# A change to a kernel

A Trainium2 kernel in Tile. Each change is traced through the code before it is run; then its result is given, and at the end why.

## The inputs

From the reference program:

~~~python
D_MODEL = 2048
BATCH = 1
SEQ = 1024
DEPTH = 2
POOL_WIDTH = D_MODEL // 2
POOL_WINDOWS = (2, 4, 8, 16)
POOL_GROUP = POOL_WIDTH // len(POOL_WINDOWS)
DIFF_WIDTH = D_MODEL // 2
DIFF_HEAD_DIM = 64
DIFF_HEADS = DIFF_WIDTH // (2 * DIFF_HEAD_DIM)
AB_WIDTH = POOL_WIDTH + DIFF_WIDTH
AB_IN = POOL_WIDTH + 3 * DIFF_WIDTH + AB_WIDTH
FOURIER_WIDTH = D_MODEL
FOURIER_GROUPS = 4
FOURIER_GROUP = FOURIER_WIDTH // FOURIER_GROUPS
C_IN = 2 * FOURIER_WIDTH
Q_BLOCK = 128
NORM_EPS = 1e-6
N_AB_LAYERS = (DEPTH + 1) // 2
N_C_LAYERS = DEPTH // 2
kernel_name = "hybrid_pool_diffattn_fourier_encoder"
_first_inputs = setup_inputs
~~~

The reference program's inputs, by name, type and shape:

~~~text
x: float32 [1, 1024, 2048]
c: float32 [1, 2048]
norm_w: float32 [2, 2048]
ada_w: float32 [2, 2048, 6144]
ada_b: float32 [2, 6144]
w_in_ab: float32 [1, 2048, 6144]
w_pool: float32 [1, 4, 256, 256]
pool_scale: float32 [1, 1024]
q_norm_w: float32 [1, 64]
k_norm_w: float32 [1, 64]
lambda_q1: float32 [1, 64]
lambda_k1: float32 [1, 64]
lambda_q2: float32 [1, 64]
lambda_k2: float32 [1, 64]
subln_w: float32 [1, 128]
w_out_ab: float32 [1, 2048, 2048]
w_in_c: float32 [1, 2048, 4096]
w_fourier: float32 [1, 4, 512, 512]
w_out_c: float32 [1, 2048, 2048]
~~~

## The kernel

This version passes the check below. Parts that the changes do not touch are left out, as marked.

~~~python
from contextlib import ExitStack
import numpy as np
import concourse.bass as bass
import concourse.tile as tile
from concourse import mybir
from concourse.masks import make_identity
from concourse._compat import with_exitstack
F32 = mybir.dt.float32
F32R = mybir.dt.float32r
I32 = mybir.dt.int32
AF = mybir.ActivationFunctionType
ALU = mybir.AluOpType
PSUM = bass.MemoryType.PSUM
DRAM = bass.MemoryType.DRAM
D = 2048
S = 1024
KT = 16
BESIDE = 13
HEADS = 8
EPS = 1e-6
WINDOWS = (2, 4, 8, 16)
LAMBDA_INIT = 0.8 - 0.6
NP = 516
SEG = 258
AB_START = (32, 33, 0, 1)
AB_ORDER = (1, 34, 35, 2, 3, 36, 37, 4, 5, 38, 39, 6, 7) + tuple(
    t for j in range(8) for t in (8 + j, 16 + j, 24 + j)) + tuple(range(40, 48))
C_C, C_NW, C_AB, C_PS, C_QW, C_KW, C_SUB, C_LAM = 0, 16, 48, 144, 152, 153, 154, 155
N_COLS = 159
@with_exitstack
def encoder_trunk_kernel(ctx, tc, xT, cols, ada_ss, ada_rest, ab_start, ab_rest, w_pool, ab_out,
# ... lines 32 to 35 left out
    P = 128
    def finish(**t):
        for n in t:
            if dbg and n in dbg:
                nc.sync.dma_start(dbg[n], t[n])
    dr = ctx.enter_context(tc.tile_pool(name="dr", bufs=1, space=DRAM))
    def scratch(name, shape):
        return dr.tile(shape, F32, name=name, tag=name)
# ... lines 44 to 47 left out
    v_d = scratch("v_d", [HEADS, P, 2, S])
    gb_d = scratch("gb_d", [HEADS, P, S])
    xp_d = scratch("xp_d", [KT, P, S])
# ... lines 51 to 58 left out
    cst = ctx.enter_context(tc.tile_pool(name="cst", bufs=1))
    def const(name, shape, dt=F32):
        return cst.tile(shape, dt, name=name, tag=name)
# ... lines 62 to 65 left out
    ident = const("ident", [P, P])
# ... lines 67 to 78 left out
    scale = [const(f"scale{i}", [P, KT]) for i in range(2)]
    gate = [const(f"gate{i}", [P, KT]) for i in range(2)]
# ... lines 81 to 83 left out
    nc.vector.reciprocal(out=cact, in_=cact)
# ... lines 85 to 92 left out
    neglam = const("neglam", [P, 1])
    wp = ctx.enter_context(tc.tile_pool(name="wp", bufs=3))
    py = ctx.enter_context(tc.tile_pool(name="py", bufs=16))
    def split(src, hi, lo, eng):
        nc.scalar.copy(hi, src)
        eng.tensor_tensor(out=lo, in0=src, in1=hi.bitcast(F32), op=ALU.subtract)
    def split_w(src, eng):
        n = src.shape[-1]
        wh = wp.tile([P, NP], F32R, name="wh", tag="wh")
        wl = wp.tile([P, NP], F32R, name="wl", tag="wl")
        split(src, wh[:, :n], wl[:, :n], eng)
        return wh, wl
    def load_w(src, eng=None):
        raw = wp.tile([P, 2, 512], F32, name="raw", tag="raw")
        nc.sync.dma_start(raw, src)
        for u in range(2):
            yield split_w(raw[:, u], eng or nc.gpsimd)
    H0, H1 = slice(0, 512), slice(512, 1024)
    def mm_k(ps, w, a, first, last, halves=(H0, H1)):
        for n, (i, j) in enumerate(((0, 0), (0, 1), (1, 0))):
            for hs in halves:
                nc.tensor.matmul(ps[:, hs], lhsT=w[i], rhs=a[j][:, hs],
                                 start=(first and n == 0), stop=(last and n == 2))
    def cols_of(w, j):
        return [p[:, 128 * j:128 * j + 128] for p in w]
    def start_tiles(ps, src, act, halves=((H0, H1),) * 4):
        for kc in range(KT // 2):
            for u, w in enumerate(load_w(src[kc])):
                k = 2 * kc + u
                a = act(k)
                for m in range(4):
                    mm_k(ps[m], cols_of(w, m), a, k == 0, k == KT - 1, halves[m])
    def m_tile(ps, chunks, act, halves=(H0, H1), first=True, last=True):
        k, k_n = 0, 8 * len(chunks)
        for src in chunks:
            for w in load_w(src):
                for j in range(4):
                    mm_k(ps, cols_of(w, j), act[k], first and k == 0, last and k == k_n - 1, halves)
                    k += 1
    def rsqrt_mean(pool, sums, n, tag="t"):
        r0 = pool.tile([P, S], F32, name="r0", tag=tag)
        nc.scalar.activation(r0, sums, AF.Ln, bias=eps_c, scale=1.0 / n)
        nc.scalar.activation(r0, r0, AF.Exp, scale=-0.5)
        w = pool.tile([P, S], F32, name="w", tag=tag)
        nc.scalar.activation(w, r0, AF.Square)
        nc.vector.scalar_tensor_tensor(out=w, in0=sums, scalar=n * EPS, in1=w,
                                       op0=ALU.add, op1=ALU.mult)
        nc.vector.tensor_scalar(out=w, in0=w, scalar1=-0.5 / n, scalar2=1.5,
                                op0=ALU.mult, op1=ALU.add)
        nc.vector.tensor_tensor(out=r0, in0=r0, in1=w, op=ALU.mult)
        return r0
    def ada_chunk(acc, w, kc):
        for u in range(2):
            k = 2 * kc + u
            if k == 0:
                nc.vector.tensor_scalar(out=acc, in0=w[:, u], scalar1=cact[:, 0:1], scalar2=None,
                                        op0=ALU.mult)
            else:
                nc.vector.scalar_tensor_tensor(out=acc, in0=w[:, u], scalar=cact[:, k:k + 1],
                                               in1=acc, op0=ALU.mult, op1=ALU.add)
    def column(pst, acc, j, n):
        for b in range(n):
            nc.tensor.matmul(pst[:, j + b:j + b + 1], lhsT=acc[:, 128 * b:128 * b + 128],
                             rhs=ones[:, 0:1], start=True, stop=True)
    def set_shift(i, k, n, pst):
        o = C_AB + 48 * i + k
        nc.vector.tensor_tensor(out=shift[i][:, k:k + n], in0=pst, in1=col[:, o:o + n], op=ALU.add)
    def set_scale(i, k, n, pst):
        o = C_AB + 48 * i + 16 + k
        s = scale[i][:, k:k + n]
        nc.vector.tensor_tensor(out=s, in0=pst, in1=col[:, o:o + n], op=ALU.add)
        nc.vector.scalar_tensor_tensor(out=s, in0=s, scalar=1.0,
                                       in1=col[:, C_NW + 16 * i + k:C_NW + 16 * i + k + n],
                                       op0=ALU.add, op1=ALU.mult)
    def set_gate(i, k, n, pst):
        o = C_AB + 48 * i + 32 + k
        nc.vector.tensor_tensor(out=gate[i][:, k:k + n], in0=pst, in1=col[:, o:o + n], op=ALU.add)
    px = ExitStack()
    pz = px.enter_context(tc.tile_pool(name="pz", bufs=16, reuse_waits="tile"))
    st, psx = ExitStack(), ExitStack()
    psp = psx.enter_context(tc.tile_pool(name="ps0", bufs=3, space=PSUM))
    sp = st.enter_context(tc.tile_pool(name="start", bufs=3))
    ps = psp.tile([P, S], F32, name="ps", tag="ps")
    xs = []
    for k in range(KT):
        x = pz.tile([P, S], F32, name="x", tag="z")
        nc.sync.dma_start(x, xT[k])
        xs.append(x)
        sq = sp.tile([P, S], F32, name="sq", tag="t")
        nc.scalar.activation(sq, x, AF.Square)
        for hs in (H0, H1):
# ... lines 184 to 189 left out
    ps = psp.tile([P, 512], F32, name="col", tag="col", bufs=1)
# ... lines 191 to 195 left out
    def make_h(k, x, hf, i, pool, tag, eng):
        nc.vector.tensor_tensor(out=hf, in0=x, in1=rstd, op=ALU.mult)
        nc.vector.tensor_scalar(out=hf, in0=hf, scalar1=scale[i][:, k:k + 1],
                                scalar2=shift[i][:, k:k + 1], op0=ALU.mult, op1=ALU.add)
        hh = pool.tile([P, S], F32R, name="hh", tag=tag)
        hl = pool.tile([P, S], F32R, name="hl", tag=tag)
        split(hf, hh, hl, eng)
        hs_r[k] = (hh, hl)
    acc_ps = [psp.tile([P, S], F32, name="ps", tag="ps") for _ in range(3)]
    acc_ps.append(psp.tile([P, 512], F32, name="psh", tag="psh", bufs=1))
    def h_of(k):
        if hs_r[k] is None:
            G = k // 2
            acc = sp.tile([P, 512], F32, name="acc", tag="acc", bufs=2)
            for kc in range(8):
                w = sp.tile([P, 2, 512], F32, name="w", tag="ada", bufs=6)
                nc.sync.dma_start(w, ada_ss[G, kc])
                ada_chunk(acc, w, kc)
            pst = psp.tile([P, 512], F32, name="col", tag="col", bufs=1)
# ... lines 215 to 217 left out
            for kk in (2 * G, 2 * G + 1):
                hf = sp.tile([P, S], F32, name="hf", tag="t")
                make_h(kk, xs[kk], hf, 0, *((py, "y") if kk < 8 else (pz, "z")), nc.gpsimd)
        return hs_r[k]
    start_tiles(acc_ps, ab_start, h_of, ((H0, H1),) * 3 + ((H0,),))
    st.close()
    wk = px.enter_context(tc.tile_pool(name="wk1", bufs=4, reuse_waits="tile"))
    def ada_work():
        for G in range(16):
            acc = wk.tile([P, 512], F32, name="acc", tag="acc", bufs=1)
            for kc in range(8):
                w = wk.tile([P, 2, 512], F32, name="adaw", tag="ada", bufs=2)
                nc.sync.dma_start(w, ada_rest[G, kc])
                ada_chunk(acc, w, kc)
                if kc % 3 == 2:
                    yield
            pst = psp.tile([P, S], F32, name="aux", tag="aux")
            column(pst, acc, 0, 4)
            part, k = G // 4, 4 * (G % 4)
            ((lambda *a: set_gate(0, *a)), (lambda *a: set_shift(1, *a)),
             (lambda *a: set_scale(1, *a)), (lambda *a: set_gate(1, *a)))[part](k, 4, pst[:, 0:4])
            yield
    pooled = {}
    def open_u(ps, half=None):
        u = wk.tile([P, 1040], F32, name="u", tag="t")
        nc.vector.memset(u[:, 0:8], 0.0)
        nc.vector.memset(u[:, 1032:1040], 0.0)
        nc.scalar.copy(u[:, 8:8 + ps.shape[-1]], ps)
        return u
    def evac_u(t, u):
        g, w = t // 2, WINDOWS[t // 2]
        s2 = wk.tile([P, 1040], F32, name="s2", tag="s2", bufs=1)
        nc.gpsimd.tensor_tensor(out=s2[:, 1:1039], in0=u[:, 0:1038], in1=u[:, 1:1039], op=ALU.add)
        win = s2
        if w >= 4:
            s4 = wk.tile([P, 1040], F32, name="s4", tag="t")
            nc.vector.tensor_tensor(out=s4[:, 2:1038], in0=s2[:, 1:1037], in1=s2[:, 3:1039], op=ALU.add)
            win = s4
        if w >= 8:
            nc.gpsimd.tensor_tensor(out=s2[:, 4:1036], in0=s4[:, 2:1034], in1=s4[:, 6:1038], op=ALU.add)
            win = s2
        if w >= 16:
            nc.vector.tensor_tensor(out=s4[:, 8:1032], in0=s2[:, 4:1028], in1=s2[:, 12:1036], op=ALU.add)
            win = s4
        p = wk.tile([P, S], F32, name="p", tag="t")
# ... lines 263 to 269 left out
        ph = wk.tile([P, S], F32R, name="ph", tag="sh", bufs=2)
        pl = wk.tile([P, S], F32R, name="pl", tag="sl", bufs=2)
        split(p, ph, pl, nc.gpsimd)
        pooled[t] = (ph, pl)
        if t % 2:
            raw = wk.tile([P, 512], F32, name="rp", tag="ada", bufs=2)
            nc.sync.dma_start(raw, w_pool[g])
            w = [wk.tile([P, 512], F32R, name=f"wpl{i}", tag=f"wpl{i}", bufs=1) for i in range(2)]
            split(raw, *w, nc.gpsimd)
            for d in range(2):
                y = wk.tile([P, S], F32, name="ga", tag="t")
                nc.sync.dma_start(y, ga_d[2 * g + d])
                po = psp.tile([P, S], F32, name="aux", tag="aux")
                for k in range(2):
                    mm_k(po, cols_of(w, 2 * k + d), pooled[t - 1 + k], k == 0, k == 1)
                c = C_PS + 2 * g + d
                nc.vector.scalar_tensor_tensor(out=y, in0=po, scalar=col[:, c:c + 1], in1=y,
                                               op0=ALU.mult, op1=ALU.mult)
                nc.sync.dma_start(ya_d[2 * g + d], y)
    def evac_qk(ps, w_col, store):
        sq = wk.tile([P, S], F32, name="sq", tag="t")
        nc.scalar.activation(sq, ps, AF.Square)
        sh = wk.tile([P, S], F32R, name="sh", tag="sh", bufs=2)
        sl = wk.tile([P, S], F32R, name="sl", tag="sl", bufs=2)
        split(sq, sh, sl, nc.vector)
        pn = psp.tile([P, S], F32, name="aux", tag="aux")
        for n, part in enumerate((sh, sl)):
            for hs in (H0, H1):
                nc.tensor.matmul(pn[:, hs], lhsT=blk_r, rhs=part[:, hs], start=(n == 0), stop=(n == 1))
        r = rsqrt_mean(wk, pn, 64)
        nc.vector.scalar_tensor_tensor(out=r, in0=ps, scalar=w_col, in1=r, op0=ALU.mult, op1=ALU.mult)
        sh = wk.tile([P, S], F32R, name="sh", tag="sh", bufs=2)
        sl = wk.tile([P, S], F32R, name="sl", tag="sl", bufs=2)
        split(r, sh, sl, nc.gpsimd)
        store(sh.bitcast(F32), sl.bitcast(F32))
    def store_q(h):
        def f(hi, lo):
            for j in range(2):
                for n, part in enumerate((hi, lo)):
                    for r in range(2):
                        nc.sync.dma_start(
                            q_d[h, :, 64 * r:64 * r + 64, 2 * j + n].rearrange("a p c -> p a c"),
                            part[64 * j:64 * j + 64].rearrange("p (a c) -> p a c", a=4))
        return f
    def store_k(h):
        def f(hi, lo):
            for j in range(2):
                for n, part in enumerate((hi, lo)):
                    nc.sync.dma_start(k_d[h, 64 * n:64 * n + 64, j], part[64 * j:64 * j + 64])
        return f
    def evac_v(h, ps):
        v = wk.tile([P, S], F32, name="v", tag="t")
        nc.scalar.copy(v, ps)
        pv = psp.tile([P, S], F32, name="aux", tag="aux")
        for t in range(8):
            nc.tensor.transpose(pv[:, 128 * t:128 * t + 128], v[:, 128 * t:128 * t + 128], ident)
        sh = wk.tile([P, S], F32R, name="sh", tag="sh", bufs=2)
        sl = wk.tile([P, S], F32R, name="sl", tag="sl", bufs=2)
        split(pv, sh, sl, nc.vector)
        nc.sync.dma_start(v_d[h, :, 0], sh.bitcast(F32))
        nc.sync.dma_start(v_d[h, :, 1], sl.bitcast(F32))
    def evac(t, ps):
        if t < 8:
# ... lines 333 to 339 left out
        else:
            y = wk.tile([P, S], F32, name="sg", tag="t")
            nc.scalar.activation(y, ps, AF.Silu)
            nc.sync.dma_start(ga_d[t - 32] if t < 40 else gb_d[t - 40], y)
    for t, ps in zip(AB_START[:3], acc_ps):
        evac(t, ps)
# ... lines 346 to 348 left out
    psp = psx.enter_context(tc.tile_pool(name="ps1", bufs=2, space=PSUM, reuse_waits="tile"))
    ada_it = ada_work()
    for n, t in enumerate(AB_ORDER):
        ps = psp.tile([P, S], F32, name="ps", tag="ps")
        if n == 0:
            m_tile(ps, [ab_rest[n, 0], ab_rest[n, 1]], hs_r, (H1,))
            nc.scalar.copy(u1[:, 520:1032], ps[:, H1])
            evac_u(t, u1)
        else:
            m_tile(ps, [ab_rest[n, 0], ab_rest[n, 1]], hs_r)
            evac(t, ps)
        next(ada_it, None)
        if n % 2:
            next(ada_it, None)
    for _ in ada_it:
        pass
    px.close()
    psx.close()
    if stop <= 1:
        return finish(ya=ya_d, q=q_d, k=k_d, v=v_d, gb=gb_d, gate0=gate[0], gate1=gate[1],
                    shift0=shift[0], shift1=shift[1], scale0=scale[0], scale1=scale[1], neglam=neglam)
    px = ExitStack()
    pb = px.enter_context(tc.tile_pool(name="att2", bufs=2, reuse_waits="tile"))
    pd = px.enter_context(tc.tile_pool(name="att0", bufs=2, reuse_waits="tile"))
    pa = px.enter_context(tc.tile_pool(name="att1", bufs=2, reuse_waits="tile"))
    psx = ExitStack()
    psa = psx.enter_context(tc.tile_pool(name="ps2", bufs=1, space=PSUM, reuse_waits="tile"))
    def load_y(keep, ktag, pool, src, tag, eng=None):
        t = pool.tile([P, S], F32, name="yt", tag=tag)
        nc.sync.dma_start(t, src)
        yh = keep.tile([P, S], F32R, name="yh", tag=ktag)
        yl = keep.tile([P, S], F32R, name="yl", tag=ktag)
        split(t, yh, yl, eng or nc.gpsimd)
        return yh, yl
    def out_a():
        for m in range(BESIDE):
            w2 = list(load_w(ab_out[m, 0]))
            x = pd.tile([P, S], F32, name="xo", tag="xo", bufs=1)
            nc.sync.dma_start(x, xT[m])
            for hs in (H0, H1):
                po = psa.tile([P, 512], F32, name="po", tag="po", bufs=1)
                for k in range(8):
                    w = cols_of(w2[k // 4], k % 4)
                    for n, (i, j) in enumerate(((0, 0), (0, 1), (1, 0))):
                        nc.tensor.matmul(po, lhsT=w[i], rhs=ya[k][j][:, hs],
                                         start=(k == 0 and n == 0), stop=(k == 7 and n == 2))
                    if k == 7:
                        nc.vector.scalar_tensor_tensor(out=x[:, hs], in0=po, scalar=gate[0][:, m:m + 1],
                                                       in1=x[:, hs], op0=ALU.mult, op1=ALU.add)
                    yield
            nc.sync.dma_start(xp_d[m], x)
    def softmaxes(h, t, q, kk, tq):
        off = 896 - 128 * t
        sm = pa.tile([P, 8], F32, name="sm", tag="sm", bufs=6)
        s = []
        for j in range(2):
            pq = psa.tile([P, S], F32, name="pq", tag="pq", bufs=2)
            for n in range(2):
                for hs in (H0, H1):
                    nc.tensor.matmul(pq[:, hs], lhsT=q[:, 2 * j + n, 128 * tq:128 * tq + 128],
                                     rhs=kk[j][:, hs], start=(n == 0), stop=(n == 1))
            e = pb.tile([P, S], F32, name=f"s{j}", tag=f"s{j}", bufs=3 - j)
            nc.vector.tensor_tensor_reduce(out=e, in0=pq, in1=dist[:, off:off + S], scale=-2.0 ** -(h + 1),
                                           scalar=3.0e38, op0=ALU.add, op1=ALU.min,
                                           accum_out=sm[:, j:j + 1])
            nc.scalar.activation(e, e, AF.Exp, bias=sm[:, j:j + 1], scale=-1.0,
                                 accum_out=sm[:, 2 + j:3 + j])
            s.append(e)
        nc.vector.reciprocal(out=sm[:, 4:6], in_=sm[:, 2:4])
        nc.vector.tensor_tensor(out=sm[:, 6:7], in0=sm[:, 5:6], in1=neglam, op=ALU.mult)
        nc.gpsimd.tensor_scalar(out=s[0], in0=s[0], scalar1=sm[:, 4:5], scalar2=None, op0=ALU.mult)
        nc.vector.scalar_tensor_tensor(out=s[0], in0=s[1], scalar=sm[:, 6:7], in1=s[0],
                                       op0=ALU.mult, op1=ALU.add)
        return s[0]
    def head_load(h):
        kk = []
        for j in range(2):
            kk.append(pa.tile([P, S], F32R, name="k", tag="k", bufs=3))
            nc.gpsimd.dma_start(kk[j], k_d[h, :, j])
        return kk
    def q_load(h, pr):
        q = pa.tile([P, 4, 256], F32R, name="q", tag="q")
        nc.gpsimd.dma_start(q, q_d[h, pr])
        return q
    def turn(a, tq, th, tl):
        qs = slice(128 * tq, 128 * tq + 128)
        for b in range(2):
            pt = psa.tile([P, 4, P], F32, name="pt", tag="pt", bufs=2)
            for i in range(4):
                kt = 4 * b + i
                nc.tensor.transpose(pt[:, i], a[:, 128 * kt:128 * kt + 128], ident)
            split(pt, th[:, 4 * b:4 * b + 4, qs], tl[:, 4 * b:4 * b + 4, qs], nc.vector)
    def values(v, th, tl, oc, pr):
        po = psa.tile([P, 256], F32, name="pav", tag="pav", bufs=1)
        for kt in range(8):
            vs = slice(128 * kt, 128 * kt + 128)
            for n, (w, a) in enumerate(((0, th), (0, tl), (1, th))):
                nc.tensor.matmul(po, lhsT=v[w][:, vs], rhs=a[:, kt],
                                 start=(kt == 0 and n == 0), stop=(kt == 7 and n == 2))
        nc.vector.tensor_scalar(out=oc[:, 256 * pr:256 * pr + 256], in0=po, scalar1=2.0 ** 64,
                                scalar2=-2.0 ** 64, op0=ALU.min, op1=ALU.max)
    def head_norm(h, oc):
        sq = pd.tile([P, S], F32, name="sqo", tag="g", bufs=1)
        nc.scalar.activation(sq, oc, AF.Square, scale=2.0 ** -32)
        th = pb.tile([P, S], F32R, name="sqh", tag="nh", bufs=1)
        tl = pb.tile([P, S], F32R, name="sql", tag="nl", bufs=1)
        split(sq, th, tl, nc.gpsimd)
        yield
        pst = psa.tile([P, 512], F32, name="pst", tag="pav", bufs=1)
        for t in range(8):
            for n, part in enumerate((th, tl)):
                nc.tensor.matmul(pst[:, 2 * t:2 * t + 2], lhsT=part[:, 128 * t:128 * t + 128],
                                 rhs=ones_r[:, 0:2], start=(n == 0), stop=(n == 1))
        ms = pst[:, 0:16].rearrange("p (t o) -> p t o", o=2)[:, :, 0]
        z = pa.tile([P, 6, 8], F32, name="z8", tag="z8", bufs=1)
        zi = pa.tile([P, 8], I32, name="zi", tag="zi", bufs=1)
        nc.vector.tensor_scalar(out=z[:, 0], in0=ms, scalar1=1.0 / 128, scalar2=EPS * 2.0 ** -64,
                                op0=ALU.mult, op1=ALU.add)
        nc.vector.tensor_scalar(out=z[:, 1], in0=ms, scalar1=2.0 ** 64, scalar2=2.0 ** -32,
                                op0=ALU.is_lt, op1=ALU.mult)
        nc.vector.tensor_scalar(out=zi, in0=z[:, 0].bitcast(I32), scalar1=1, scalar2=None,
                                op0=ALU.logical_shift_right)
        nc.vector.tensor_scalar(out=zi, in0=zi, scalar1=-1, scalar2=0x5f3759df, op0=ALU.mult, op1=ALU.add)
        nc.vector.tensor_scalar(out=z[:, 2], in0=z[:, 0], scalar1=-0.5, scalar2=None, op0=ALU.mult)
        y = zi.bitcast(F32)
        for it in range(4):
            nc.vector.tensor_tensor(out=z[:, 3], in0=z[:, 2], in1=y, op=ALU.mult)
            nc.vector.tensor_tensor(out=z[:, 3], in0=z[:, 3], in1=y, op=ALU.mult)
            nc.vector.scalar_tensor_tensor(out=z[:, 4], in0=z[:, 3], scalar=1.5, in1=y,
                                           op0=ALU.add, op1=ALU.mult)
            y = z[:, 4]
        nc.vector.tensor_tensor(out=z[:, 4], in0=z[:, 4], in1=z[:, 1], op=ALU.mult)
        zh = pa.tile([P, 8], F32R, name="zh", tag="zh", bufs=1)
        nc.vector.tensor_copy(zh, z[:, 4])
        nc.vector.tensor_tensor(out=z[:, 5], in0=z[:, 4], in1=zh.bitcast(F32), op=ALU.subtract)
        dh = pb.tile([P, 8, P], F32R, name="dh", tag="nh", bufs=1)
        dl = pb.tile([P, 8, P], F32R, name="dl", tag="nl", bufs=1)
        for dst, r in ((dh, zh.bitcast(F32)), (dl, z[:, 5])):
            nc.gpsimd.tensor_tensor(out=dst,
                                    in0=ident.rearrange("p (o n) -> p o n", o=1).broadcast_to([P, 8, P]),
                                    in1=r.rearrange("p (t o) -> p t o", o=1).broadcast_to([P, 8, P]),
                                    op=ALU.mult)
        yield
        g = pd.tile([P, S], F32, name="g", tag="g", bufs=1)
        nc.sync.dma_start(g, gb_d[h])
        nc.gpsimd.tensor_tensor(out=g, in0=oc, in1=g, op=ALU.mult)
        for b, hs in enumerate((H0, H1)):
            pr = psa.tile([P, 512], F32, name="pr", tag="pav", bufs=1)
            nc.tensor.matmul(pr, lhsT=ones_r, rhs=dh[:, 4 * b:4 * b + 4], start=True, stop=False)
            nc.tensor.matmul(pr, lhsT=ones_r, rhs=dl[:, 4 * b:4 * b + 4], start=False, stop=True)
            nc.scalar.activation(oc[:, hs], pr, AF.Identity, scale=subw)
        nc.gpsimd.tensor_tensor(out=oc, in0=oc, in1=g, op=ALU.mult)
        nc.sync.dma_start(yb_d[h], oc)
        yield
    st8 = {}
    def finish_tile(u):
        h, t = divmod(u, 8)
        pr, tq = divmod(t, 2)
        if t == 0:
            st8["v"] = [pb.tile([P, S], F32R, name="v", tag="v", bufs=3) for _ in range(2)]
            for n in range(2):
                nc.gpsimd.dma_start(st8["v"][n], v_d[h, :, n])
            st8["oc"] = pd.tile([P, S], F32, name="oc", tag="t")
        if tq == 0:
            st8["th"] = pb.tile([P, 8, 256], F32R, name="th", tag="th")
            st8["tl"] = pb.tile([P, 8, 256], F32R, name="tl", tag="tl")
        turn(st8.pop("a"), tq, st8["th"], st8["tl"])
        if tq == 1:
            values(st8["v"], st8["th"], st8["tl"], st8["oc"], pr)
        if "norm" in st8:
            if next(st8["norm"], 1):
                del st8["norm"]
        if t == 7:
            st8["norm"] = head_norm(h, st8["oc"])
            next(st8["norm"])
    kk = head_load(0)
    q = q_load(0, 0)
    dist = pa.tile([P, 1920], F32, name="dist", tag="dist", bufs=1)
    nc.sync.dma_start(dist, t_dist)
    ya = [load_y(py, "y", pd, ya_d[k], "t", nc.gpsimd if k % 2 else nc.vector) for k in range(8)]
    beside, done = out_a(), 0
    for u in range(8 * HEADS + 1):
        if u < 8 * HEADS:
            h, t = divmod(u, 8)
            if t == 0 and h:
                kk = head_load(h)
            if t % 2 == 0 and u:
                q = q_load(h, t // 2)
            a = softmaxes(h, t, q, kk, t % 2)
        if u:
            finish_tile(u - 1)
        st8["a"] = a
        while done < 16 * BESIDE * (u + 1) // (8 * HEADS):
            next(beside, None)
            done += 1
    for _ in beside:
        pass
    for _ in st8["norm"]:
        pass
    px.close()
    psx.close()
    if stop <= 2:
        return finish(yb=yb_d, xp=xp_d)
    px = ExitStack()
    pz = px.enter_context(tc.tile_pool(name="pz2", bufs=16, reuse_waits="tile"))
    wk = px.enter_context(tc.tile_pool(name="wk3", bufs=4, reuse_waits="tile"))
    psx = ExitStack()
    psp = psx.enter_context(tc.tile_pool(name="ps3", bufs=3, space=PSUM, reuse_waits="tile"))
    yb = [load_y(pz, "z", wk, yb_d[k], "t") for k in range(8)]
    pss = psp.tile([P, S], F32, name="pss", tag="aux", bufs=1)
    full = {m: psp.tile([P, S], F32, name="ps", tag="ps") for m in range(BESIDE, KT)}
    for m in full:
        m_tile(full[m], [ab_out[m, 0]], ya, last=False)
    for i, m in enumerate(list(range(BESIDE, KT)) + list(range(BESIDE))):
        x = wk.tile([P, S], F32, name="x1", tag="t")
        nc.sync.dma_start(x, xp_d[m] if m < BESIDE else xT[m])
        if m < BESIDE:
            ps = psp.tile([P, S], F32, name="ps", tag="ps")
            m_tile(ps, [ab_out[m, 1]], yb)
        else:
            ps = full[m]
            m_tile(ps, [ab_out[m, 1]], yb, first=False)
        nc.vector.scalar_tensor_tensor(out=x, in0=ps, scalar=gate[0][:, m:m + 1], in1=x,
                                       op0=ALU.mult, op1=ALU.add)
        nc.sync.dma_start(x1_d[m], x)
        sq = wk.tile([P, S], F32, name="sq", tag="t")
        nc.scalar.activation(sq, x, AF.Square)
        sh = wk.tile([P, S], F32R, name="sh", tag="sh", bufs=2)
        sl = wk.tile([P, S], F32R, name="sl", tag="sl", bufs=2)
        split(sq, sh, sl, nc.vector)
        for n, part in enumerate((sh, sl)):
            for hs in (H0, H1):
                nc.tensor.matmul(pss[:, hs], lhsT=ones_r, rhs=part[:, hs],
                                 start=(i == 0 and n == 0), stop=(i == KT - 1 and n == 1))
    rstd = rsqrt_mean(wk, pss, D)
    def table(src, name):
        raw = wp.tile([P, 2, 256], F32, name="raw", tag="raw")
        nc.sync.dma_start(raw, src)
        hi = wk.tile([P, 2, 256], F32R, name=name + "h", tag=name + "h", bufs=1)
        lo = wk.tile([P, 2, 256], F32R, name=name + "l", tag=name + "l", bufs=1)
        split(raw, hi, lo, nc.vector)
        return hi, lo
    cosc = table(t_cosc[:, :, 0:256], "cc")
    altc = table(t_cosc[:, :, 256:512], "ca")
    sinc = table(t_sinc, "sc")
    alt = wk.tile([P, 8], F32, name="alt", tag="alt", bufs=1)
    nc.sync.dma_start(alt, t_alt)
    def channel_dft(g):
        mid = wk.tile([P, 512], F32, name="mid", tag="mid", bufs=1)
        nc.sync.dma_start(mid, w4mid[g:g + 1, :].broadcast_to([P, 512]))
        ra = wp.tile([P, 2, 512], F32, name="ra", tag="raw")
        nc.sync.dma_start(ra, w4ab[g, 0])
        rb = wp.tile([P, 2, 512], F32, name="rb", tag="raw")
        nc.sync.dma_start(rb, w4ab[g, 1])
        for par in range(2):
            f = wk.tile([P, 2, 512], F32, name="f", tag="t")
            nc.vector.tensor_tensor(out=f, in0=ra, in1=rb, op=ALU.add if par == 0 else ALU.subtract)
            w2 = [wk.tile([P, 2, 512], F32R, name=n, tag=n, bufs=2) for n in ("sh", "sl")]
            split(f, *w2, nc.vector)
            tabs = [(cosc if par == 0 else sinc, slice(128 * c, 128 * c + 128)) for c in range(2)]
            if par == 0:
                tabs.append((altc, slice(127 - g, 255 - g)))
            pm = psp.tile([P, 2, 512], F32, name="pm", tag="aux", bufs=1)
            for c, (tab, cs) in enumerate(tabs):
                if c == 2:
                    pm = psp.tile([P, 2, 512], F32, name="pm", tag="aux", bufs=1)
                for k in range(2):
                    for n, (i, j) in enumerate(((0, 0), (0, 1), (1, 0))):
                        nc.tensor.matmul(pm[:, c % 2], lhsT=tab[i][:, k, cs], rhs=w2[j][:, k],
                                         start=(k == 0 and n == 0), stop=(k == 1 and n == 2))
                if c == 0:
                    continue
                nb = 2 if c == 1 else 1
                m = wk.tile([P, 2, 512], F32, name="m", tag="t")[:, 0:nb]
                if par == 0:
                    a = alt[:, 4:5] if c == 1 else alt[:, g:g + 1]
                    for b in range(nb):
                        nc.vector.scalar_tensor_tensor(out=m[:, b], in0=mid, scalar=a, in1=pm[:, b],
                                                       op0=ALU.mult, op1=ALU.add)
                else:
                    nc.vector.tensor_copy(m, pm)
                sh = wk.tile([P, 2, 512], F32R, name="sh", tag="sh", bufs=2)[:, 0:nb]
                sl = wk.tile([P, 2, 512], F32R, name="sl", tag="sl", bufs=2)[:, 0:nb]
                split(m, sh, sl, nc.vector)
                dst = m1_d[g, par] if c == 1 else m1x_d[g].rearrange("p (h o) n -> p h o n", o=1)
                nc.sync.dma_start(dst[:, 0], sh.bitcast(F32))
                nc.sync.dma_start(dst[:, 1], sl.bitcast(F32))
    hs_r = [None] * KT
    mid_h = const("mid_h", [P, KT])
    def h1_of(k):
        if hs_r[k] is None:
            hf = wk.tile([P, S], F32, name="hf", tag="t")
            nc.sync.dma_start(hf, x1_d[k])
            make_h(k, hf, hf, 1, *((py, "y") if k < 8 else (pz, "z")), nc.vector)
            eo = wk.tile([P, S], F32, name="eo", tag="t")
            nc.gpsimd.tensor_tensor(out=eo[:, 1:512], in0=hf[:, 1:512], in1=hf[:, 1023:512:-1], op=ALU.add)
            nc.gpsimd.tensor_tensor(out=eo[:, 513:1024], in0=hf[:, 1:512], in1=hf[:, 1023:512:-1],
                                    op=ALU.subtract)
            nc.vector.tensor_copy(eo[:, 0:1024:512], hf[:, 0:1].broadcast_to([P, 2]))
            nc.vector.tensor_copy(mid_h[:, k:k + 1], hf[:, 512:513])
            nc.sync.dma_start(heo_d[k], eo)
        return hs_r[k]
    def evac_g(m, ps):
        y = wk.tile([P, S], F32, name="sg", tag="t")
        nc.scalar.activation(y, ps, AF.Silu)
        nc.sync.dma_start(sg_d[m], y)
    acc_ps = [psp.tile([P, S], F32, name="ps", tag="ps") for _ in range(3)]
    acc_ps.append(psp.tile([P, S], F32, name="ps3", tag="aux", bufs=1))
    start_tiles(acc_ps, c_start, h1_of)
    for m, ps in enumerate(acc_ps):
        evac_g(m, ps)
    for m in range(4, KT):
        if m in (6, 8, 10, 12):
            channel_dft(m // 2 - 3)
        ps = psp.tile([P, S], F32, name="ps", tag="ps")
# ... lines 664 to 667 left out
    if stop <= 4:
        return finish(x1=x1_d, sg=sg_d, heo=heo_d, m1=m1_d, m1x=m1x_d, mid_h=mid_h)
    px = ExitStack()
    p5 = px.enter_context(tc.tile_pool(name="p5", bufs=2, reuse_waits="tile"))
    psx = ExitStack()
    ps5 = psx.enter_context(tc.tile_pool(name="ps5", bufs=2, space=PSUM, reuse_waits="tile"))
    altp_f = p5.tile([P, NP], F32, name="altp_f", tag="t2", bufs=3)
    nc.sync.dma_start(altp_f, t_altp)
    altp = p5.tile([P, NP], F32R, name="altp", tag="altp", bufs=1)
    nc.vector.tensor_copy(altp, altp_f)
    x256 = [p5.tile([P, 4, P], F32R, name=f"x256{n}", tag=f"x256{n}", bufs=1) for n in range(2)]
    x512 = [p5.tile([P, P], F32R, name=f"x512{n}", tag=f"x512{n}", bufs=1) for n in range(2)]
    for z in x256:
        for s in range(4):
            nc.vector.tensor_scalar(out=z[:, s], in0=ident, scalar1=0.0, scalar2=None, op0=ALU.mult)
    for z in x512:
        nc.vector.tensor_scalar(out=z, in0=ident, scalar1=0.0, scalar2=None, op0=ALU.mult)
    y1 = []
    for par in range(2):
        nw = SEG if par == 0 else 256
        segs = ((0, 0, 258), (1, 258, 516)) if par == 0 else ((0, 0, 512),)
        hx = []
        for i in range(8):
            raw = wp.tile([P, 2, 512], F32, name="hraw", tag="raw")
            nc.sync.dma_start(raw, heo_d[2 * i:2 * i + 2, :, 512 * par:512 * par + 512].rearrange("k p s -> p k s"))
            hh = py.tile([P, 2, 512], F32R, name="hh", tag="y")
            hl = py.tile([P, 2, 512], F32R, name="hl", tag="y")
            split(raw, hh, hl, nc.vector)
            hx.append((hh, hl))
        us, ends = [], []
        for g in range(4):
            pu = [ps5.tile([P, 512], F32, name=f"pu{s}", tag=f"pu{s}", bufs=1) for s in range(4)]
            if par == 0:
                acc = p5.tile([P, SEG], F32, name="acc5", tag="acc5", bufs=1)
            for i in range(8):
                raw = wp.tile([P, 2, 2, SEG], F32, name="uraw", tag="raw")
                nc.sync.dma_start(raw, c_u[g, i])
                f = p5.tile([P, 2, SEG], F32, name="uf", tag="uf")
                nc.vector.tensor_tensor(out=f[:, :, :nw], in0=raw[:, :, 0, :nw], in1=raw[:, :, 1, :nw],
                                        op=ALU.add if par == 0 else ALU.subtract)
                fh = wp.tile([P, 2, SEG], F32R, name="ufh", tag="wh")
                fl = wp.tile([P, 2, SEG], F32R, name="ufl", tag="wl")
                split(f[:, :, :nw], fh[:, :, :nw], fl[:, :, :nw], nc.gpsimd)
                hh, hl = hx[i]
                for s, u in ([(s, u) for s in range(4) for u in range(2)] if i == 7 else
                             [(s, u) for u in range(2) for s in range(4)]):
                    k = 2 * i + u
                    ss = slice(128 * s, 128 * s + 128)
                    for n, (w, a) in enumerate(((hh, fh), (hh, fl), (hl, fh))):
                        nc.tensor.matmul(pu[s][:, :nw], lhsT=w[:, u, ss], rhs=a[:, u, :nw],
                                         start=(k == 0 and n == 0), stop=(k == KT - 1 and n == 2))
                for u in range(2):
                    k = 2 * i + u
# ... lines 721 to 726 left out
            uh = p5.tile([P, 4, SEG], F32R, name="uh", tag="uh", bufs=4)
            ul = p5.tile([P, 4, SEG], F32R, name="ul", tag="ul", bufs=4)
# ... lines 729 to 731 left out
            if par == 0:
                eh = p5.tile([P, SEG], F32R, name="eh", tag="eh", bufs=4)
                el = p5.tile([P, SEG], F32R, name="el", tag="el", bufs=4)
# ... lines 735 to 740 left out
        tb = [p5.tile([P, 4, NP], F32R, name=f"tb{n}", tag=f"tb{n}", bufs=1) for n in range(2)]
        for s in range(4):
            raw = p5.tile([P, NP], F32, name="traw", tag="t2", bufs=3)
            nc.sync.dma_start(raw[:, :tabw], (t_cosp if par == 0 else t_sinp)[s])
            split(raw[:, :tabw], tb[0][:, s, :tabw], tb[1][:, s, :tabw], nc.gpsimd)
        def positions(stat, end, name, bufs):
            pp = ps5.tile([P, 2, 512], F32, name="pp", tag="pp")
# ... lines 748 to 758 left out
            ah = p5.tile([P, NP], F32R, name="ah", tag=name + "h", bufs=bufs)
            al = p5.tile([P, NP], F32R, name="al", tag=name + "l", bufs=bufs)
# ... lines 761 to 768 left out
        for g in range(4):
            parts = []
            for c in range(2):
                m1 = p5.tile([P, 2, 512], F32R, name="m1", tag="m1", bufs=3)
# ... lines 773 to 777 left out
            if par == 0:
                m1x = p5.tile([P, 2, 512], F32R, name="m1x", tag="m1x", bufs=1)
                nc.gpsimd.dma_start(m1x, m1x_d[g])
                parts.append((lambda w, ds: m1x[:, w, ds], a256))
            for d in range(4):
                kd = 4 * g + d
                ds = slice(128 * d, 128 * d + 128)
                pp = ps5.tile([P, 2, 512], F32, name="pp", tag="pp")
# ... lines 786 to 791 left out
                if par == 0:
                    yt = p5.tile([P, NP], F32, name="yt", tag="t2", bufs=3)
# ... lines 794 to 796 left out
                ye = p5.tile([P, NP], F32, name="ye", tag="t2", bufs=3)
                nc.sync.dma_start(ye, yae_d[kd])
                sg = p5.tile([P, S], F32, name="sg", tag="sg")
                nc.sync.dma_start(sg, sg_d[kd])
                dn = p5.tile([P, NP], F32, name="dn", tag="t2", bufs=3)
# ... lines 802 to 807 left out
                if kd < 8:
                    yh = py.tile([P, S], F32R, name="yh", tag="y")
                    yl = py.tile([P, S], F32R, name="yl", tag="y")
# ... lines 811 to 819 left out
    p6 = px.enter_context(tc.tile_pool(name="p6", bufs=16, reuse_waits="tile"))
    psx = ExitStack()
    psp = psx.enter_context(tc.tile_pool(name="ps6", bufs=4, space=PSUM, reuse_waits="tile"))
    for kd in range(8, KT):
        yt = p6.tile([P, S], F32, name="yt", tag="t", bufs=4)
        nc.sync.dma_start(yt, yc_d[kd])
        yh = p6.tile([P, S], F32R, name="yh", tag="y")
        yl = p6.tile([P, S], F32R, name="yl", tag="y")
        split(yt, yh, yl, nc.vector)
        y1.append((yh, yl))
    def evac_o(m, ps):
        x = p6.tile([P, S], F32, name="x", tag="t", bufs=4)
        nc.sync.dma_start(x, x1_d[m])
        nc.vector.scalar_tensor_tensor(out=x, in0=ps, scalar=gate[1][:, m:m + 1], in1=x,
                                       op0=ALU.mult, op1=ALU.add)
        nc.sync.dma_start(out[m], x)
    acc_ps = [psp.tile([P, S], F32, name="ps", tag="ps") for _ in range(4)]
# ... lines 837 to 839 left out
    for m in range(4, KT):
        ps = psp.tile([P, S], F32, name="ps", tag="ps")
# ... lines 842 to 845 left out
def _tiles(w, order):
    w = w.reshape(2, 8, 128, -1, 128)[:, :, :, list(order)]
    return np.ascontiguousarray(w.transpose(3, 0, 2, 1, 4)).reshape(len(order), 2, 128, 2, 512)
def _start(w, order):
    w = w.reshape(8, 2, 128, -1, 128)[:, :, :, list(order)].reshape(8, 2, 128, 512)
    return np.ascontiguousarray(w.transpose(0, 2, 1, 3))
def _columns(v):
    return np.asarray(v).reshape(-1, 128).T
# ... lines 854 to 862 left out
    dist = -np.abs(p[:, None] - (np.arange(1920)[None] - 896)).astype(f)
# ... lines 864 to 877 left out
    live = (k <= 512)
# ... lines 879 to 926 left out
NAMES = ("xT", "cols", "ada_ss", "ada_rest", "ab_start", "ab_rest", "w_pool", "ab_out", "c_start", "c_gate",
         "c_u", "w4ab", "w4mid", "o_start", "c_out", "t_edge", "t_dist", "t_cosc", "t_sinc", "t_alt", "t_cosp",
         "t_sinp", "t_altp")
def kernel(**inputs):
    import concourse.bacc as _bacc
    from concourse.bass_utils import run_bass_kernel_spmd as _run
    arrays = layouts(**inputs)
    nc = _bacc.Bacc("TRN2", target_bir_lowering=False, num_devices=1)
    args = [nc.dram_tensor(n + "_in", arrays[n].shape, F32, kind="ExternalInput").ap() for n in NAMES]
    out = nc.dram_tensor("outT", (KT, 128, S), F32, kind="ExternalOutput").ap()
    with tile.TileContext(nc) as tc:
        encoder_trunk_kernel(tc, *args, out)
    r = _run(nc, [{n + "_in": arrays[n] for n in NAMES}], core_ids=[0])
    return np.ascontiguousarray(r.results[0]["outT"].reshape(D, S).T).reshape(1, S, D)
~~~

## The check

Each version is built for the chip and then run in the instruction-level simulator with its race detector on. The run must end, and the outputs must be finite and agree with the reference within bounds. A version can fail by a data race, a semaphore race, a deadlock, NaN or inf, wrong values, a read of memory that it has not written, or a refusal by the build. The simulator fills memory that was never written with NaN and refuses most reads of bytes that still belong to an earlier tile. Tile gives a tile its slot at its first write; tiles of one tag take their slots in the order in which the code first writes them, while other ready work may be reordered; a deadlock over slots is found when the kernel is built. The race detector takes semaphore waits and drains, with what follows from them, as order. Queue order serves between TensorE's matmuls and transposes, except in the row-tile case below; on another engine it does not order a compute instruction's write after an earlier compute instruction's read, whatever the distance. It also counts as data races, when nothing orders them, two engines on one PSUM bank and 32-partition quadrant, reads included; two matmuls from different row tiles of one tiling mode into one bank and quadrant; and two Pool instructions in which different Q7 cores both read or both write the same 16 partitions, the cores being counted from each operand's start partition. A wait on an engine's compute instruction covers its earlier compute instructions. Most reads of SBUF or PSUM bytes last written under another tensor's name are refused, padding included.

## Change 1, to the kernel above

~~~diff
--- before.py
+++ after.py
@@ -392,34 +392,33 @@
                     for n, (i, j) in enumerate(((0, 0), (0, 1), (1, 0))):
                         nc.tensor.matmul(po, lhsT=w[i], rhs=ya[k][j][:, hs],
                                          start=(k == 0 and n == 0), stop=(k == 7 and n == 2))
-                    if k == 7:
-                        nc.vector.scalar_tensor_tensor(out=x[:, hs], in0=po, scalar=gate[0][:, m:m + 1],
-                                                       in1=x[:, hs], op0=ALU.mult, op1=ALU.add)
-                    yield
-            nc.sync.dma_start(xp_d[m], x)
-    def softmaxes(h, t, q, kk, tq):
-        off = 896 - 128 * t
-        sm = pa.tile([P, 8], F32, name="sm", tag="sm", bufs=6)
-        s = []
-        for j in range(2):
-            pq = psa.tile([P, S], F32, name="pq", tag="pq", bufs=2)
-            for n in range(2):
-                for hs in (H0, H1):
-                    nc.tensor.matmul(pq[:, hs], lhsT=q[:, 2 * j + n, 128 * tq:128 * tq + 128],
-                                     rhs=kk[j][:, hs], start=(n == 0), stop=(n == 1))
-            e = pb.tile([P, S], F32, name=f"s{j}", tag=f"s{j}", bufs=3 - j)
-            nc.vector.tensor_tensor_reduce(out=e, in0=pq, in1=dist[:, off:off + S], scale=-2.0 ** -(h + 1),
-                                           scalar=3.0e38, op0=ALU.add, op1=ALU.min,
-                                           accum_out=sm[:, j:j + 1])
-            nc.scalar.activation(e, e, AF.Exp, bias=sm[:, j:j + 1], scale=-1.0,
-                                 accum_out=sm[:, 2 + j:3 + j])
-            s.append(e)
-        nc.vector.reciprocal(out=sm[:, 4:6], in_=sm[:, 2:4])
-        nc.vector.tensor_tensor(out=sm[:, 6:7], in0=sm[:, 5:6], in1=neglam, op=ALU.mult)
-        nc.gpsimd.tensor_scalar(out=s[0], in0=s[0], scalar1=sm[:, 4:5], scalar2=None, op0=ALU.mult)
-        nc.vector.scalar_tensor_tensor(out=s[0], in0=s[1], scalar=sm[:, 6:7], in1=s[0],
-                                       op0=ALU.mult, op1=ALU.add)
-        return s[0]
+                        if k == 7 and n == 2:
+                            nc.vector.scalar_tensor_tensor(out=x[:, hs], in0=po, scalar=gate[0][:, m:m + 1],
+                                                           in1=x[:, hs], op0=ALU.mult, op1=ALU.add)
+                            if hs is H1:
+                                nc.sync.dma_start(xp_d[m], x)
+                        yield
+    def scores(unit, j):
+        off = 896 - 128 * unit["t"]
+        tq, sm = unit["t"] % 2, unit["sm"]
+        pq = psa.tile([P, S], F32, name="pq", tag="pq", bufs=2)
+        for n in range(2):
+            for hs in (H0, H1):
+                nc.tensor.matmul(pq[:, hs], lhsT=unit["q"][:, 2 * j + n, 128 * tq:128 * tq + 128],
+                                 rhs=unit["k"][j][:, hs], start=(n == 0), stop=(n == 1))
+        e = pb.tile([P, S], F32, name=f"s{j}", tag=f"s{j}", bufs=3 - j)
+        nc.vector.tensor_tensor_reduce(out=e, in0=pq, in1=dist[:, off:off + S],
+                                       scale=-2.0 ** -(unit["h"] + 1), scalar=3.0e38, op0=ALU.add,
+                                       op1=ALU.min, accum_out=sm[:, j:j + 1])
+        nc.scalar.activation(e, e, AF.Exp, bias=sm[:, j:j + 1], scale=-1.0, accum_out=sm[:, 2 + j:3 + j])
+        unit["s"].append(e)
+        if j:
+            s = unit["s"]
+            nc.vector.reciprocal(out=sm[:, 4:6], in_=sm[:, 2:4])
+            nc.vector.tensor_tensor(out=sm[:, 6:7], in0=sm[:, 5:6], in1=neglam, op=ALU.mult)
+            nc.scalar.activation(s[0], s[0], AF.Identity, scale=sm[:, 4:5])
+            nc.vector.scalar_tensor_tensor(out=s[0], in0=s[1], scalar=sm[:, 6:7], in1=s[0],
+                                           op0=ALU.mult, op1=ALU.add)
     def head_load(h):
         kk = []
         for j in range(2):
@@ -430,23 +429,27 @@
         q = pa.tile([P, 4, 256], F32R, name="q", tag="q")
         nc.gpsimd.dma_start(q, q_d[h, pr])
         return q
-    def turn(a, tq, th, tl):
+    def turn(unit, b):
+        tq, a = unit["t"] % 2, unit["s"][0]
         qs = slice(128 * tq, 128 * tq + 128)
-        for b in range(2):
-            pt = psa.tile([P, 4, P], F32, name="pt", tag="pt", bufs=2)
-            for i in range(4):
-                kt = 4 * b + i
-                nc.tensor.transpose(pt[:, i], a[:, 128 * kt:128 * kt + 128], ident)
-            split(pt, th[:, 4 * b:4 * b + 4, qs], tl[:, 4 * b:4 * b + 4, qs], nc.vector)
-    def values(v, th, tl, oc, pr):
-        po = psa.tile([P, 256], F32, name="pav", tag="pav", bufs=1)
-        for kt in range(8):
+        pt = psa.tile([P, 4, P], F32, name="pt", tag="pt", bufs=2)
+        for i in range(4):
+            kt = 4 * b + i
+            nc.tensor.transpose(pt[:, i], a[:, 128 * kt:128 * kt + 128], ident)
+        split(pt, unit["th"][:, 4 * b:4 * b + 4, qs], unit["tl"][:, 4 * b:4 * b + 4, qs], nc.vector)
+    def values(unit, b):
+        if b == 0:
+            unit["po"] = psa.tile([P, 256], F32, name="pav", tag="pav", bufs=1)
+        po = unit["po"]
+        for kt in range(4 * b, 4 * b + 4):
             vs = slice(128 * kt, 128 * kt + 128)
-            for n, (w, a) in enumerate(((0, th), (0, tl), (1, th))):
-                nc.tensor.matmul(po, lhsT=v[w][:, vs], rhs=a[:, kt],
+            for n, (w, a) in enumerate(((0, "th"), (0, "tl"), (1, "th"))):
+                nc.tensor.matmul(po, lhsT=unit["v"][w][:, vs], rhs=unit[a][:, kt],
                                  start=(kt == 0 and n == 0), stop=(kt == 7 and n == 2))
-        nc.vector.tensor_scalar(out=oc[:, 256 * pr:256 * pr + 256], in0=po, scalar1=2.0 ** 64,
-                                scalar2=-2.0 ** 64, op0=ALU.min, op1=ALU.max)
+        if b:
+            c = 128 * unit["t"]
+            nc.vector.tensor_scalar(out=unit["oc"][:, c:c + 256], in0=po, scalar1=2.0 ** 64,
+                                    scalar2=-2.0 ** 64, op0=ALU.min, op1=ALU.max)
     def head_norm(h, oc):
         sq = pd.tile([P, S], F32, name="sqo", tag="g", bufs=1)
         nc.scalar.activation(sq, oc, AF.Square, scale=2.0 ** -32)
@@ -500,51 +503,65 @@
         nc.gpsimd.tensor_tensor(out=oc, in0=oc, in1=g, op=ALU.mult)
         nc.sync.dma_start(yb_d[h], oc)
         yield
-    st8 = {}
-    def finish_tile(u):
+    N = 8 * HEADS
+    units = []
+    def new_unit(u):
         h, t = divmod(u, 8)
-        pr, tq = divmod(t, 2)
+        unit = dict(h=h, t=t, s=[], sm=pa.tile([P, 8], F32, name="sm", tag="sm", bufs=6))
+        unit["k"] = head_load(h) if t == 0 else units[-1]["k"]
+        unit["q"] = q_load(h, t // 2) if t % 2 == 0 else units[-1]["q"]
+        units.append(unit)
+    def open_unit(unit, last):
+        h, t = unit["h"], unit["t"]
         if t == 0:
-            st8["v"] = [pb.tile([P, S], F32R, name="v", tag="v", bufs=3) for _ in range(2)]
+            unit["v"] = [pb.tile([P, S], F32R, name="v", tag="v", bufs=3) for _ in range(2)]
             for n in range(2):
-                nc.gpsimd.dma_start(st8["v"][n], v_d[h, :, n])
-            st8["oc"] = pd.tile([P, S], F32, name="oc", tag="t")
-        if tq == 0:
-            st8["th"] = pb.tile([P, 8, 256], F32R, name="th", tag="th")
-            st8["tl"] = pb.tile([P, 8, 256], F32R, name="tl", tag="tl")
-        turn(st8.pop("a"), tq, st8["th"], st8["tl"])
-        if tq == 1:
-            values(st8["v"], st8["th"], st8["tl"], st8["oc"], pr)
-        if "norm" in st8:
-            if next(st8["norm"], 1):
-                del st8["norm"]
-        if t == 7:
-            st8["norm"] = head_norm(h, st8["oc"])
-            next(st8["norm"])
-    kk = head_load(0)
-    q = q_load(0, 0)
+                nc.gpsimd.dma_start(unit["v"][n], v_d[h, :, n])
+            unit["oc"] = pd.tile([P, S], F32, name="oc", tag="t")
+        else:
+            unit["v"], unit["oc"] = last["v"], last["oc"]
+        if t % 2 == 0:
+            unit["th"] = pb.tile([P, 8, 256], F32R, name="th", tag="th")
+            unit["tl"] = pb.tile([P, 8, 256], F32R, name="tl", tag="tl")
+        else:
+            unit["th"], unit["tl"] = last["th"], last["tl"]
+    new_unit(0)
     dist = pa.tile([P, 1920], F32, name="dist", tag="dist", bufs=1)
     nc.sync.dma_start(dist, t_dist)
     ya = [load_y(py, "y", pd, ya_d[k], "t", nc.gpsimd if k % 2 else nc.vector) for k in range(8)]
-    beside, done = out_a(), 0
-    for u in range(8 * HEADS + 1):
-        if u < 8 * HEADS:
-            h, t = divmod(u, 8)
-            if t == 0 and h:
-                kk = head_load(h)
-            if t % 2 == 0 and u:
-                q = q_load(h, t // 2)
-            a = softmaxes(h, t, q, kk, t % 2)
-        if u:
-            finish_tile(u - 1)
-        st8["a"] = a
-        while done < 16 * BESIDE * (u + 1) // (8 * HEADS):
+    beside, spent, norm = out_a(), 0, []
+    FIRST, TAIL, EACH = 2, 6, 9
+    def fill(n):
+        for _ in range(n):
             next(beside, None)
-            done += 1
-    for _ in beside:
-        pass
-    for _ in st8["norm"]:
-        pass
+    with tc.manual_schedule(engines={mybir.EngineType.PE}):
+        for i in range(-2, N + TAIL):
+            n = EACH if FIRST <= i < N else 0
+            if i >= N:
+                n = -(-(48 * BESIDE - EACH * (N - FIRST)) // TAIL)
+            if -2 < i < N - 2:
+                new_unit(i + 2)
+            if i < N - 2:
+                scores(units[i + 2], 0)
+            fill(n // 3)
+            if 0 <= i < N:
+                open_unit(units[i], units[i - 1])
+                turn(units[i], 0)
+            if 2 <= i < N + 2:
+                values(units[i - 2 - i % 2], i % 2)
+            if i < N - 2:
+                scores(units[i + 2], 1)
+            fill(n // 3)
+            if 0 <= i < N:
+                turn(units[i], 1)
+            fill(n - 2 * (n // 3))
+            for g in norm:
+                next(g, None)
+            if 2 <= i < N + 2 and i % 8 == 1:
+                norm = [head_norm(units[i - 3]["h"], units[i - 3]["oc"])]
+                next(norm[0])
+        for _ in beside:
+            pass
     px.close()
     psx.close()
     if stop <= 2:
~~~

### Trace

1. Hunks in order.
- `out_a`: `yield` now comes after every matmul. The `po` evacuation moves inside the `n` loop, and the `xp_d[m]` store fires at `hs is H1`.
- `softmaxes` becomes `scores(unit, j)`. Tags `pq`, `s0`, `s1` and tile `sm` stay, and the scaling of `s[0]` moves from Pool to ScalarE with `AF.Identity`.
- `turn(unit, b)` does one half per call. `values(unit, b)` does four `kt` per call and keeps `unit["po"]`, tag `pav`, between calls.
- The driver: `new_unit`, `open_unit`, and a loop over `i` from -2 to 69 under `tc.manual_schedule(engines={mybir.EngineType.PE})`, with `norm` stepped once per trip.

2. PSUM of `ps2`: `pq` is 4 KiB by 2, so 4 banks. `pt` is 2 KiB by 2, so 2 banks. `po` takes 1 and `pav` takes 1. That is 8 banks, the whole 16 KiB per partition, unchanged. `pav` has one slot for three names: `po` of `values`, and `pst` and `pr` of the untouched body of `head_norm`.

3. Does `fill` drain exactly? One `m` yields 2 halves x 8 k x 3 = 48 times, so 624 in all. Trips 2 to 63 take 62 x 9 = 558. The tail takes 66/6 = 11 for each of 6 trips, and 66 + 558 = 624. The accumulation in tag `po` sits in its own bank, so other matmuls between its parts do not touch its bits. The evacuation follows k = 7, n = 2, the `stop` matmul. At the end of `H1` both halves of `x` are written before the store. Counts agree.

4. Are the unit references right? At i = 0, `open_unit(units[0], units[-1])` passes a wrong predecessor, but t = 0 takes the fresh branches for `v`, `oc`, `th` and `tl`, so `last` is never read. For odd t, `th` comes from units[i-1], the even partner. `values(units[i - 2 - i % 2], i % 2)`: i = 2 gives unit 0, b = 0; i = 3 gives unit 0, b = 1; i = 64 and 65 give unit 62. The two turns writing `th` for units 0 and 1 come in trips 0 and 1, before trip 2 reads it. The column `c = 128 * t` for t = 6 is 768, equal to the old 256 * 3.

5. Softmax slots. `s0` has 3: in trip i, `scores(units[i + 2], 0)` needs a third beside those of units i and i+1; unit i-1 was turned in trip i-1. `s1` has 2 and is finished within the unit's own scores. `sm` has 6, with at most about 3 live. `q` has 2 and `k` 3: in trip 6 head 1 loads its keys, and head 0's last scores were issued in trip 5, so every PE reader precedes the new user. These slots turn over in PE order.

6. The new ScalarE instruction, `activation(s[0], s[0], AF.Identity, scale=sm[:, 4:5])`: SBUF in and out, fp32, with a per-partition pointer scale, which the Trainium skill's ScalarE page allows. `sm[:, 4:6]` is written by the reciprocal just before; Tile orders that across engines. Legal.

7. `v` has 3 slots and two tiles per head. In trip 8 head 1's second tile needs head 0's first, last read by `values(units[6], 1)` in trip 9. Head 1's values start in trip 10, after that read on PE. `th` (2 slots): units 0 and 2 hold both when unit 4 opens at i = 4, and unit 0's last read is at i = 3. `oc` (tag `t`, 2 slots): head 2 opens at trip 16, when head 0's norm has long ended. All are satisfied in order.

8. Now `pav`, trip by trip around the first norm.
- Trip 8: `values(units[6], 0)` writes `po` of unit 6 into the slot.
- Trip 9: `values(units[6], 1)` ends with the clamp into `oc`. Then `i % 8 == 1`, so `head_norm(0, oc)` is created and advanced to its first `yield`: `sq`, `th` and `tl`, with no PSUM.
- Trip 10: `values(units[8], 0)` runs first. It takes a new `pav` tile and issues 12 matmuls, kt 0 to 3. The accumulation stays open; the remaining 12 matmuls and the clamp come in trip 11. Later in trip 10, `for g in norm: next(g, None)` resumes the norm, which executes `pst = psa.tile([P, 512], F32, name="pst", tag="pav", bufs=1)` and 16 matmuls into it.
- Trip 11: `values(units[8], 1)` writes kt 4 to 7 into the same `unit["po"]`, and the clamp reads it.

9. Question: can `pst` have the slot in trip 10? A tile's release depends on all its accessors, and those of unit 8's `po` include the trip-11 matmuls and clamp. So the first `pst` matmul waits for the trip-11 clamp, and that clamp waits for the trip-11 matmuls. Can those overtake `pst`? Tags hand out slots in code order, and `po` of unit 8 is first written before `pst`, so the order cannot be swapped. Without the new scope the scheduler could lift the rest of `values` above `pst`. With PE named in `manual_schedule`, the text asks for PE instructions in written order, and `pst` stands ahead of the trip-11 matmuls on PE. `pst` needs the clamp, the clamp needs later PE work, and that work stands behind `pst`: a closed cycle.

10. Does a different parity elsewhere avoid it? Norms start at i = 9, 17, ..., 57, 65, and the second step always falls on an even trip, where `values(..., 0)` has just opened `pav`. Only the last (trip 66) is free, since `2 <= i < N + 2` stops values at 65. Third steps (`pr`) fall on odd trips after the clamp and would be free. Seven of eight heads meet the cycle, the first in trip 10. The old code issued all 24 matmuls and the clamp in one `values` call before advancing the norm, so no open `pav` tile spanned a norm step.

11. Remaining places: `sqh`/`dh` share `nh` with one slot, and `dh` is written after the `pst` matmuls have read `sqh`, which is consistent. `ya` is loaded before the scope. The body of `manual_schedule` is not printed; its reading as fixed written order on PE rests on its name and argument.

12. Weighing: no race, unwritten read or illegal operand turned up. The single-slot `pav` cycle in trip 10 holds on every schedule that keeps PE in written order, and slot deadlocks are found when the kernel is built. The forecast is a deadlock, reported by the build. The remaining doubt is whether the scope lets PE work overtake.

Verdict before the run: it deadlocks (chance of passing: 6 in 100).

### Result

The version deadlocked.

~~~text
DeadlockException: Deadlock detected!
Tile k_8953 (needed by I-8954, InstDMACopy from kernel.py::426) is waiting for a slot of tag 'k' (without tag= or offset=, a tile's tag is its name) of pool 'att1' (bufs=3); all of that tag's slots are held by k_8375, k_8377, k_8951.
Tile raw_10016 (needed by I-10017, InstDMACopy from kernel.py::107) is waiting for a slot of tag 'raw' (without tag= or offset=, a tile's tag is its name) of pool 'wp' (bufs=3); all of that tag's slots are held by raw_8877, raw_9216, raw_9624.
Tile wh_8883 (needed by I-8885, InstTensorCopy from kernel.py::97) is waiting for a slot of tag 'wh' (without tag= or offset=, a tile's tag is its name) of pool 'wp' (bufs=3); all of that tag's slots are held by wh_8487, wh_8491, wh_8879.
Tile xo_8887 (needed by I-8888, InstDMACopy from kernel.py::387) is waiting for a slot of tag 'xo' (without tag= or offset=, a tile's tag is its name) of pool 'att0' (bufs=1); all of that tag's slots are held by xo_8495.
Tile q_8955 (needed by I-8956, InstDMACopy from kernel.py::430) is waiting for a slot of tag 'q' (without tag= or offset=, a tile's tag is its name) of pool 'att1' (bufs=2); all of that tag's slots are held by q_8642, q_8818.
Tile v_9089 (needed by I-9091, InstDMACopy from kernel.py::519) is waiting for a slot of tag 'v' (without tag= or offset=, a tile's tag is its name) of pool 'att2' (bufs=3); all of that tag's slots are held by v_8525, v_8526, v_9088.
Tile pst_8703 (needed by I-8704, InstMatmult from kernel.py::463) is waiting for a slot of tag 'pav' of pool 'ps2' (bufs=1); all of that tag's slots are held by pav_8665.
If the tiles on a line above must be live at the same time, raise bufs= for their tag or give some of them another tag.
  line 954, in kernel: with tile.TileContext(nc) as tc:
~~~

## Trying a fix

Steps 8 to 10 found it: `pst_8703` waits at line 463 for the one `pav` slot, held by the half-filled `pav_8665`. The repair must step norms only after the clamp, on odd trips; a second slot would need a ninth PSUM bank.

~~~diff
--- before.py
+++ after.py
@@ -556,5 +556,5 @@
                 turn(units[i], 1)
             fill(n - 2 * (n // 3))
-            for g in norm:
+            for g in norm if i % 2 else ():
                 next(g, None)
             if 2 <= i < N + 2 and i % 8 == 1:
~~~

Head 0's norm now steps in trips 9, 11 and 13, each after the clamp, so no open `pav` sum spans `pst` or `pr`. The last norm steps in trips 65, 67 and 69, and 69 is the last trip. `oc`, `nh`, `nl` and `g` are free before the next head needs them. The other waits look like consequences; a race or a second cycle that the deadlock hid remains the risk. Chance of passing: 87 in 100.

The patched version passed the check.

The run confirms that stepping norms on odd trips removes the cycle and that the deadlock hid no second fault that the check finds; the patched version was not run on a chip. It cures the fault. It gives up stepping a norm on consecutive trips. "must step norms only after the clamp, on odd trips" is too narrow: the start of an even trip, before `values(..., 0)`, also lies outside an open sum.

## Why change 1 failed

The deciding rule is one slot on a shared tag, plus written order on PE: a tile keeps its slot until its last use, so a PE write that opens another tile of the tag can never start when it stands, in the fixed order, between the first tile's PE writes. The slot count is in the code; the order rests on the scope's name and the results. Before the change, one `values` call issued all 24 matmuls and the clamp before the norm advanced.

On a chip. The build stops while the instructions are being ordered, so no program exists and nothing reaches a chip.

The trace in hindsight. Steps 8 and 9 decided it, and they hold. So do the counts: 48 yields per `m`, 624 in all, 558 plus 66; norms created at trips 9 to 65, with the first seven of the eight stepping into an open `pav`.

Step 9 rested on a reading of `manual_schedule`, marked as such in steps 11 and 12; the deadlock fits written order on PE. Which head the message concerns is not printed, so trip 10 is likely. The slot counts of steps 5 and 7 are not contradicted: the patched version leaves those slots as they were and passes, so the waits on `k`, `q` and `v` likely followed from the stalled PE.

To carry over. When a change splits an accumulation over a one-slot PSUM tag into two calls and fixes the engine's order, check that no other user of that tag is issued between the two halves.
